# A change to a kernel

A Trainium2 kernel in raw Bass. Each change is traced through the code before it is run; then its result is given, and at the end why.

## The inputs

From the reference program:

~~~python
D_MODEL = 1024
BATCH = 1
SEQ = 256
DEPTH = 2
CONV_WIDTH = 512
CONV_K = 3
MLA_HEADS = 8
MLA_NOPE = 64
MLA_ROPE = 32
MLA_V = 64
MLA_Q_RANK = 256
MLA_KV_RANK = 128
ROPE_THETA = 10000.0
SB_HEADS = 8
SB_HEAD_DIM = 64
SB_WIDTH = SB_HEADS * SB_HEAD_DIM
Q_BLOCK = 128
N_BRANCHES = 3
OFF_CONV = 0
OFF_CQ = OFF_CONV + 3 * CONV_WIDTH
OFF_CKV = OFF_CQ + MLA_Q_RANK
OFF_KR = OFF_CKV + MLA_KV_RANK
OFF_SB = OFF_KR + MLA_ROPE
OFF_GATE = OFF_SB + 3 * SB_WIDTH
IN_COLS = OFF_GATE + N_BRANCHES * D_MODEL
N_GROUPS = 4
EXPERTS_PER_GROUP = 8
N_EXPERTS = N_GROUPS * EXPERTS_PER_GROUP
TOP_K_IN_GROUP = 2
D_EXPERT = 256
EPS = 1e-6
kernel_name = "hybrid_conv_mla_stickbreak_hiermoe"
_drawn_inputs = setup_inputs
def setup_inputs(seed: int = 0) -> dict:
    key = jax.random.key(seed)
    ks = jax.random.split(key, 24)
    f32 = jnp.float32
    def nrm(k, shape, fan_in):
        return jax.random.normal(k, shape, f32) * (fan_in ** -0.5)
    def gain(k, shape):
        return 1.0 + 0.02 * jax.random.normal(k, shape, f32)
    x = jax.random.normal(ks[0], (BATCH, SEQ, D_MODEL), f32)
    offsets = jax.random.randint(ks[1], (BATCH, 1), 0, 4096, dtype=jnp.int32)
    positions = offsets + jnp.arange(SEQ, dtype=jnp.int32)[None, :]
    return {
        "x": x,
        "positions": positions,
        "attn_norm": gain(ks[2], (DEPTH, D_MODEL)),
        "w_in": nrm(ks[3], (DEPTH, D_MODEL, IN_COLS), D_MODEL),
        "b_gate": 0.02 * jax.random.normal(ks[4], (DEPTH, N_BRANCHES * D_MODEL), f32),
        "conv_w": nrm(ks[5], (DEPTH, CONV_K, CONV_WIDTH), CONV_K),
        "w_out_conv": nrm(ks[6], (DEPTH, CONV_WIDTH, D_MODEL), CONV_WIDTH),
        "q_norm": gain(ks[7], (DEPTH, MLA_Q_RANK)),
        "kv_norm": gain(ks[8], (DEPTH, MLA_KV_RANK)),
        "w_uq": nrm(ks[9], (DEPTH, MLA_Q_RANK, MLA_HEADS * (MLA_NOPE + MLA_ROPE)), MLA_Q_RANK),
        "w_ukv": nrm(ks[10], (DEPTH, MLA_KV_RANK, MLA_HEADS * (MLA_NOPE + MLA_V)), MLA_KV_RANK),
        "w_out_mla": nrm(ks[11], (DEPTH, MLA_HEADS * MLA_V, D_MODEL), MLA_HEADS * MLA_V),
        "w_out_sb": nrm(ks[12], (DEPTH, SB_WIDTH, D_MODEL), SB_WIDTH),
        "w_o": nrm(ks[13], (DEPTH, D_MODEL, D_MODEL), D_MODEL),
        "ffn_norm": gain(ks[14], (DEPTH, D_MODEL)),
        "w_router_group": nrm(ks[15], (DEPTH, D_MODEL, N_GROUPS), D_MODEL),
        "b_router_group": 0.01 * jax.random.normal(ks[16], (DEPTH, N_GROUPS), f32),
        "w_router_expert": nrm(ks[17], (DEPTH, D_MODEL, N_EXPERTS), D_MODEL),
        "b_router_expert": 0.01 * jax.random.normal(ks[18], (DEPTH, N_EXPERTS), f32),
        "w_exp_gate": nrm(ks[19], (DEPTH, N_EXPERTS, D_MODEL, D_EXPERT), D_MODEL),
        "w_exp_up": nrm(ks[20], (DEPTH, N_EXPERTS, D_MODEL, D_EXPERT), D_MODEL),
        "w_exp_down": nrm(ks[21], (DEPTH, N_EXPERTS, D_EXPERT, D_MODEL), D_EXPERT),
        "final_norm": gain(ks[22], (D_MODEL,)),
    }
def setup_inputs(seed=0):
    import zlib
    import numpy as np
    out = dict(_drawn_inputs(seed))
    spreads = {}
    factors = {'b_gate': 3.22,
     'q_norm': 4.971,
     'kv_norm': 4.221,
     'b_router_group': 14.88,
     'b_router_expert': 2.678,
     'final_norm': 7.974}
    for name, (base, spread) in spreads.items():
        noise = np.random.default_rng([zlib.crc32(name.encode()), seed]).standard_normal(out[name].shape)
        drawn = base * np.exp(spread * noise) if base else spread * noise
        out[name] = __import__('jax').numpy.asarray(drawn.astype(out[name].dtype))
    for name, factor in factors.items():
        out[name] = (out[name] * factor).astype(out[name].dtype)
    return out
~~~

## The kernel

This version passes the check below. Parts that the changes do not touch are left out, as marked.

~~~python
from contextlib import ExitStack
import numpy as np
import concourse.bass as bass
from concourse import mybir
F32 = mybir.dt.float32
I32 = mybir.dt.int32
ALU = mybir.AluOpType
ACT = mybir.ActivationFunctionType
AX = mybir.AxisListType
P = 128
D = 1024
T = 256
TT = T // P
DC = D // P
DEPTH = 2
CW = 512
CB = CW // P
H = 8
NOPE, ROPE, VD = 64, 32, 64
QK = NOPE + ROPE
HALF = ROPE // 2
QR, KVR = 256, 128
SBD = 64
LAT = QR + KVR + ROPE
OFF_HC, OFF_BG, OFF_CG = 0, CW, 2 * CW
OFF_LAT = 3 * CW
OFF_SB = OFF_LAT + LAT
OFF_GATE = OFF_SB + 3 * CW
IN_COLS = OFF_GATE + 3 * D
NG, EPG = 4, 8
E = NG * EPG
FE = 256
FC = FE // P
SLOTS = 64
PAIRS = E // 2
OCTS = E // 8
EPS = 1e-6
NEG = -1e30
AREA = 21700
RING = 5
MAGIC = 1.5 * 2.0 ** 23
TWO_PI = 2.0 * np.pi
# ... lines 43 to 45 left out
PI_LOW = 3.1415925
INS = ["x", "positions", "attn_norm", "w_in", "b_gate", "conv_w", "w_out_conv", "q_norm", "kv_norm",
# ... lines 48 to 51 left out
    def __init__(self):
        self.jobs = {}
        self.n = 0
        self.freed = {"dve": 0, "act": 0}
        self.last = [None] * 8
        self.at = 0
    def add(self, key, by, banks=8):
        bank = self.at % banks
        self.at += 1
        self.place(key, by, bank)
    def place(self, key, by, bank, before=None):
        self.n += 1
        self.freed[by] += 1
        self.jobs[key] = (self.n, bank, by, self.freed[by], before if before else self.last[bank])
        self.last[bank] = key
def place_of(h):
    return (h % 2) * (H // 2) + h // 2
def head_at(place):
    return 2 * (place % (H // 2)) + place // (H // 2)
# ... lines 71 to 117 left out
        before = [p.last[4 + j] for j in range(4)]
# ... lines 119 to 143 left out
def unit_end(name, l, i):
    if name in ("qs", "ks", "vs", "lat", "hc", "bg", "cg"):
        return (name, l, 1)
    if name == "gate":
        return ("gate", l, i // 2, 2 * (i % 2) + 1)
    if name == "wy":
        return ("y", l, i, 3)
    if name == "wo":
        return ("wo", l, 3)
    if name == "gu":
        return ("gu", l, i // 2)
    return ("down", l, i, 1)
def build(nc, A, freqs_d, out_d):
# ... lines 157 to 160 left out
    with ExitStack() as ctx:
        def sb(name, shape, dt=F32):
            return ctx.enter_context(nc.sbuf_tensor(name, shape, dt))
        def sem(name):
            return ctx.enter_context(nc.semaphore(name))
        bank = [ctx.enter_context(nc.psum_tensor(f"bank{i}", [P, 512], F32)) for i in range(8)]
        ring = sb("ring", [P, RING, 4096])
        xs = sb("xs", [P, TT, D])
        xn = sb("xn", [P, TT, D])
        hT = sb("hT", [P, DC, T])
# ... lines 171 to 179 left out
        ident = sb("ident", [P, P])
        low = sb("low", [P, P])
        upx = sb("upx", [P, P])
        ones = sb("ones", [P, P])
# ... lines 184 to 196 left out
        nst = sb("nst", [P, 8, 8])
# ... lines 198 to 200 left out
        def cut(*shape, back=None):
            if back is not None:
                at[0] = back
            n = int(np.prod(shape))
            a = area[:, at[0]:at[0] + n]
            at[0] += n
            assert at[0] <= AREA, at[0]
            if len(shape) == 2:
                a = a.rearrange("p (a b) -> p a b", b=shape[1])
            elif len(shape) == 3:
                a = a.rearrange("p (a b c) -> p a b c", b=shape[1], c=shape[2])
            elif len(shape) == 4:
                a = a.rearrange("p (a b c d) -> p a b c d", b=shape[1], c=shape[2], d=shape[3])
            return a
# ... lines 215 to 238 left out
        PW = [cut(2, 8, SLOTS), cut(2, 8, SLOTS)]
        xe = [cut(DC, 512), cut(DC, 512)]
        gus = cut(2, 512)
        aT = cut(2, 2, 4, P)
        yS = cut(2, D)
        sS = cut(2, T)
        lg = cut(2, NG + E)
        lge = cut(2, E)
        r4 = cut(8, 2, NG)
        r8 = cut(10, 2, EPG)
        r1 = cut(12, 2)
        member = cut(2, E)
        comb = cut(2, E)
        rk = cut(2, E)
        pe_done = sem("pe_done")
        dve_freed = sem("dve_freed")
        act_freed = sem("act_freed")
        dve_step = sem("dve_step")
        act_step = sem("act_step")
        freed = {"dve": dve_freed, "act": act_freed}
        landed = [sem(f"unit_landed{i}") for i in range(RING)]
        consts_made = sem("consts_made")
        iota_made = sem("iota_made")
        x_landed = sem("x_landed")
        once_landed = sem("once_landed")
        small_landed = [sem(f"small_landed{l}") for l in range(DEPTH)]
        final_landed = sem("final_landed")
# ... lines 266 to 282 left out
        exp_ready = sem("exp_ready")
        pn_ready = sem("pn_ready")
        sig_ready = sem("sig_ready")
        sig_used = sem("sig_used")
        merged_ready = sem("merged_ready")
        rt_a = sem("rt_a")
        rt_b = sem("rt_b")
        member_ready = sem("member_ready")
        p_ready = sem("p_ready")
        pw_ready = sem("pw_ready")
        eg_ready = sem("eg_ready")
        out_stored = sem("out_stored")
        w_in, w_o = A["w_in"], A["w_o"]
        w_y = {0: A["w_out_conv"], 1: A["w_out_mla"], 2: A["w_out_sb"]}
        col0 = {"qs": OFF_SB, "ks": OFF_SB + CW, "vs": OFF_SB + 2 * CW, "lat": OFF_LAT,
                "hc": OFF_HC, "bg": OFF_BG, "cg": OFF_CG}
        def slot(name, l, i=0):
            return unit_of[(name, l, i)] % RING
        def cols_unit(name, l, i=0):
            w = LAT if name == "lat" else 512
            return ring[:, slot(name, l, i), 0:DC * w].rearrange("p (c n) -> p c n", c=DC)
        def rows_unit(name, l, i):
            return ring[:, slot(name, l, i), :].rearrange("p (c n) -> p c n", c=4)
        def gu_unit(l, e):
            return ring[:, slot("gu", l, e), :].rearrange("p (g c n) -> p g c n", g=2, c=DC)
        def dn_unit(l, pr):
            return ring[:, slot("dn", l, pr), :].rearrange("p (e c n) -> p e c n", e=2, c=FC)
        def wait_unit(eng, name, l, i=0):
            n = unit_of[(name, l, i)]
            eng.wait_ge(landed[n % RING], 32 * (n // RING + 1))
        def wait_pe(eng, *key):
            eng.wait_ge(pe_done, jobs[key][0])
        def wait_read(eng, *key):
            _, _, by, value, _ = jobs[key]
            eng.wait_ge(freed[by], value)
        def B(*key):
            return bank[jobs[key][1]]
        block = ctx.enter_context(nc.Block())
        @block.sync
        def _(sp):
            sp.dma_start(xs[:], A["x"].rearrange("b (t p) d -> p (b t) d", p=P)).then_inc(x_landed, 16)
            with nc.allow_non_contiguous_dma("small transposed vectors"):
                sp.dma_start(pos_i[:], A["positions"].rearrange("b (t p) -> p (b t)", p=P)).then_inc(once_landed, 16)
            sp.dma_start(frq[:], freqs_d.partition_broadcast(P)).then_inc(once_landed, 16)
            for n, (name, l, i) in enumerate(units):
                first_of_layer = name == "qs"
                if first_of_layer:
                    if l:
                        wait_pe(sp, "kv", l - 1, 3)
                        wait_pe(sp, "route", l - 1)
                        wait_read(sp, "route", l - 1)
                        wait_read(sp, "gate", l - 1, 1, 3)
                        wait_read(sp, "gather", l - 1, OCTS - 1, 6)
                        wait_read(sp, "gather", l - 1, OCTS - 1, 7)
                    s = small_landed[l]
                    with nc.allow_non_contiguous_dma("small transposed vectors"):
                        sp.dma_start(gains[:, 0, :], A["attn_norm"][l].rearrange("(p c) -> p c", c=DC)).then_inc(s, 16)
                        sp.dma_start(gains[:, 1, :], A["ffn_norm"][l].rearrange("(p c) -> p c", c=DC)).then_inc(s, 16)
                        sp.dma_start(lgain[:, 0:2], A["q_norm"][l].rearrange("(c p) -> p c", p=P)).then_inc(s, 16)
                        sp.dma_start(lgain[:, 2:3], A["kv_norm"][l].rearrange("(c p) -> p c", p=P)).then_inc(s, 16)
                        sp.dma_start(nbg[:], A["b_gate"][l].rearrange("(c p) -> p c", p=P)).then_inc(s, 16)
                        for k in range(3):
                            sp.dma_start(cw[:, k, :], A["conv_w"][l, k].rearrange("(c p) -> p c", p=P)).then_inc(s, 16)
                    sp.dma_start(rbias[:, 0:NG], A["b_router_group"][l].partition_broadcast(P)).then_inc(s, 16)
                    sp.dma_start(rbias[:, NG:], A["b_router_expert"][l].partition_broadcast(P)).then_inc(s, 16)
                    sp.dma_start(wr[:, :, 0:NG], A["w_router_group"][l].rearrange("(p c) n -> p c n", c=DC)).then_inc(s, 16)
                    sp.dma_start(wr[:, :, NG:], A["w_router_expert"][l].rearrange("(p c) n -> p c n", c=DC)).then_inc(s, 16)
                    sp.dma_start(wuq[:], A["w_uq"][l].rearrange("(c p) n -> p c n", p=P)).then_inc(s, 16)
                    sp.dma_start(wukv[:], A["w_ukv"][l]).then_inc(s, 16)
                if n >= RING:
                    wait_pe(sp, *unit_end(*units[n - RING]))
                s = landed[n % RING]
                if name in col0 or name == "gate":
                    c0 = OFF_GATE + 512 * i if name == "gate" else col0[name]
                    dst = cols_unit(name, l, i)
                    src = w_in[l].rearrange("(p c) n -> p c n", c=DC)[:, :, c0:c0 + dst.shape[2]]
                    for hh in range(2):
                        sp.dma_start(dst[:, 4 * hh:4 * hh + 4, :], src[:, 4 * hh:4 * hh + 4, :]).then_inc(s, 16)
                elif name in ("wy", "wo"):
                    src = w_o[l, CW * i:CW * (i + 1), :] if name == "wo" else w_y[i][l]
                    src = src.rearrange("(c p) n -> p c n", p=P)
                    dst = rows_unit(name, l, i)
                    for hh in range(2):
                        sp.dma_start(dst[:, 2 * hh:2 * hh + 2, :], src[:, 2 * hh:2 * hh + 2, :]).then_inc(s, 16)
                elif name == "gu":
                    dst = gu_unit(l, i)
                    for g, w in enumerate(("w_exp_gate", "w_exp_up")):
                        sp.dma_start(dst[:, g, :, :], A[w][l, i].rearrange("(p c) n -> p c n", c=DC)).then_inc(s, 16)
                else:
                    dst = dn_unit(l, i)
                    for j in range(2):
                        sp.dma_start(dst[:, j, :, :], A["w_exp_down"][l, 2 * i + j].rearrange("(p c) n -> p c n", c=FC)).then_inc(s, 16)
            wait_pe(sp, "gather", DEPTH - 1, OCTS - 1, DC - 1)
            sp.dma_start(fgain, A["final_norm"].partition_broadcast(P)).then_inc(final_landed, 16)
            sp.wait_ge(xn_ready, 2 * DEPTH * TT + 2)
            sp.dma_start(out_d.rearrange("b (t p) d -> p (b t) d", p=P), xs[:]).then_inc(out_stored, 16)
            sp.wait_ge(out_stored, 16)
        @block.gpsimd
        def _(pool):
            n = [0]
            def step(ins):
                n[0] += 1
                ins.then_inc(consts_made, 1)
                pool.wait_ge(consts_made, n[0])
            for t, v in ((ident, 0.0), (low, 1.0), (upx, 1.0), (ones, 1.0), (mneg, 0.0), (tneg, 0.0), (tkeep, -1.0)):
                step(nc.gpsimd.memset(t[:], v))
            def fill(t, op, mult, stepv, value):
                step(nc.gpsimd.affine_select(out=t[:], in_=t[:], compare_op=op, fill=value, base=0,
                                             pattern=[[stepv, P]], channel_multiplier=mult))
            fill(ident, ALU.not_equal, 1, -1, 1.0)
            fill(low, ALU.is_ge, 1, -1, 0.0)
            fill(upx, ALU.is_gt, -1, 1, 0.0)
            fill(mneg, ALU.is_ge, 1, -1, NEG)
            fill(tneg, ALU.is_gt, -1, 1, NEG)
            fill(tkeep, ALU.is_gt, -1, 1, 0.0)
            nc.gpsimd.iota(iot_i[:], [[1, SLOTS]], base=0, channel_multiplier=0).then_inc(iota_made, 1)
            CONSTS[0] = n[0]
            for l in range(DEPTH):
                pool.wait_ge(p_ready, 2 * l + 2)
                for o in range(OCTS):
                    if o >= 2:
                        wait_pe(pool, "sT", l, 4 * o - 5)
                    for t in range(TT):
                        nc.gpsimd.tensor_tensor(PW[o % 2][:, t, :, :], Ps[:, t, 8 * o:8 * o + 8, :],
                                                comb[:, t, 8 * o:8 * o + 8].unsqueeze(2).to_broadcast([P, 8, SLOTS]),
                                                ALU.mult).then_inc(pw_ready, 1)
        @block.tensor
        def _(pe):
            def begin(*key):
                before = jobs[key][4]
                if before:
                    wait_read(pe, *before)
                return B(*key)
            def blocks(name, l, unit, i, key, j):
                ps = begin(*key)
                w = cols_unit(unit, l, i)
                for b in range(2):
                    c0 = (2 * j + b) * P % 512
                    for c in range(DC):
                        mm = pe.matmul(ps[:, b * T:(b + 1) * T], w[:, c, c0:c0 + P], hT[:, c, :],
                                       start=c == 0, stop=c == DC - 1)
                mm.then_inc(pe_done, 1)
            def natural(name, l, t):
                ps = begin(name, l, t)
                w = cols_unit(name, l)
                for c in range(DC):
                    mm = pe.matmul(ps[:, 0:w.shape[2]], hT[:, c, t * P:(t + 1) * P], w[:, c, :],
                                   start=c == 0, stop=c == DC - 1)
                mm.then_inc(pe_done, 1)
            def turn_x(name, l, n):
                pe.wait_ge(xn_ready, TT * n + TT)
                for j in range(4):
                    ps = begin(name, l, j)
                    for cc in range(2):
                        for t in range(TT):
                            c = 2 * j + cc
                            mm = pe.transpose(ps[:, (2 * cc + t) * P:(2 * cc + t + 1) * P],
                                              xn[:, t, c * P:(c + 1) * P], ident[:])
                    mm.then_inc(pe_done, 1)
            def gate_and_y(l, b, src):
                for j in range(4):
# ... lines 444 to 450 left out
                    for bb in range(2):
                        m = 2 * j + bb
                        for c in range(CB):
                            mm = pe.matmul(ps[:, bb * T:(bb + 1) * T], w[:, c, m * P:(m + 1) * P], src[:, c, :],
                                           start=c == 0, stop=c == CB - 1)
                    mm.then_inc(pe_done, 1)
            pe.wait_ge(consts_made, CONSTS_N)
            for l in range(DEPTH):
# ... lines 459 to 543 left out
                for j in range(6):
# ... lines 545 to 548 left out
                    for i in range(per):
                        mm = pe.matmul(ps[:, i * nk:(i + 1) * nk], qT[0:QK, h0 + i, t * P:(t + 1) * P],
                                       kT[0:QK, h0 + i, 0:nk], start=True, stop=True)
                    mm.then_inc(pe_done, 1)
                wait_read(pe, "pvs", l, 1)
                gate_and_y(l, 2, osT)
                pe.wait_ge(pn_ready, l + 1)
                for j in range(6):
                    ps = begin("pT", l, j)
                    for i in range(4):
                        h = 4 * (j % 2) + i
                        src = (z1[:, h, :], z0[:, h, 0:P], z0[:, h, P:T])[j // 2]
                        mm = pe.transpose(ps[:, i * P:(i + 1) * P], src, ident[:])
                    mm.then_inc(pe_done, 1)
                wait_read(pe, "pT", l, 4)
                wait_read(pe, "pT", l, 5)
                for j in range(2):
                    ps = begin("pvm", l, j)
                    for i in range(4):
# ... lines 568 to 570 left out
                        mm = pe.matmul(o[:, P:T], vn[:, 1, h * VD:(h + 1) * VD], pt1[:, h, :], start=False, stop=True)
                    mm.then_inc(pe_done, 1)
                wait_read(pe, "pvm", l, 1)
                gate_and_y(l, 1, omT)
# ... lines 575 to 578 left out
                for j in range(4):
                    ps = begin("wo", l, j)
                    t, hh = j // 2, j % 2
                    for c in range(DC):
                        w = rows_unit("wo", l, c // 4)
                        mm = pe.matmul(ps[:, :], mT[:, c, t * P:(t + 1) * P], w[:, c % 4, hh * 512:(hh + 1) * 512],
                                       start=c == 0, stop=c == DC - 1)
                    mm.then_inc(pe_done, 1)
                turn_x("tr2", l, 2 * l + 1)
                wait_read(pe, "tr2", l, 2)
                wait_read(pe, "tr2", l, 3)
                ps = begin("route", l)
                for t in range(TT):
                    for c in range(DC):
                        mm = pe.matmul(ps[:, t * 64:t * 64 + NG + E], hT[:, c, t * P:(t + 1) * P], wr[:, c, :],
                                       start=c == 0, stop=c == DC - 1)
                mm.then_inc(pe_done, 1)
                pe.wait_ge(member_ready, l + 1)
                ps = begin("rank", l)
                pe.matmul(ps[:, 0:E], upx[:], member[:, 0, :], start=True, stop=True)
                pe.matmul(ps[:, E:2 * E], ones[:], member[:, 0, :], start=True, stop=False)
                pe.matmul(ps[:, E:2 * E], upx[:], member[:, 1, :], start=False, stop=True).then_inc(pe_done, 1)
                pe.wait_ge(p_ready, 2 * l + 2)
                def gather(o):
                    for c in range(DC):
                        ps = begin("gather", l, o, c)
                        for t in range(TT):
                            mm = pe.matmul(ps[:, :], xn[:, t, c * P:(c + 1) * P],
                                           Ps[:, t, 8 * o:8 * o + 8, :], start=t == 0, stop=t == TT - 1)
                        mm.then_inc(pe_done, 1)
                for o in range(OCTS):
                    gather(o)
                    wait_read(pe, "gather", l, o, DC - 2)
                    wait_read(pe, "gather", l, o, DC - 1)
                    for pr in range(4 * o, 4 * o + 4):
# ... lines 614 to 616 left out
                        for t in range(TT):
                            mm = pe.transpose(ps[:, t * P:(t + 1) * P], PW[o % 2][:, t, 2 * pr - 8 * o:2 * pr - 8 * o + 2, :], ident[:])
                        mm.then_inc(pe_done, 1)
                        wait_unit(pe, "gu", l, 2 * pr)
                        wait_unit(pe, "gu", l, 2 * pr + 1)
                        ps = begin("gu", l, pr)
                        for c in range(DC):
                            for g in range(2):
                                for e in range(2):
                                    s = (2 * pr + e) % 8 * SLOTS
                                    mm = pe.matmul(ps[e * SLOTS:(e + 1) * SLOTS, g * FE:(g + 1) * FE],
                                                   x_e[:, c, s:s + SLOTS], gu_unit(l, 2 * pr + e)[:, g, c, :],
                                                   start=c == 0 and g == 0, stop=c == DC - 1,
                                                   skip_group_check=True)
                        mm.then_inc(pe_done, 1)
                        wait_read(pe, "gu", l, pr)
                        ps = begin("guT", l, pr)
                        for g in range(2):
                            for c in range(FC):
                                mm = pe.transpose(ps[:, (FC * g + c) * P:(FC * g + c + 1) * P],
                                                  gus[:, pr % 2, g * FE + c:(g + 1) * FE:FC], ident[:])
                        mm.then_inc(pe_done, 1)
                        wait_read(pe, "guT", l, pr)
                        wait_unit(pe, "dn", l, pr)
                        for hh in range(2):
                            ps = begin("down", l, pr, hh)
                            for c in range(FC):
                                for e in range(2):
                                    mm = pe.matmul(ps[e * SLOTS:(e + 1) * SLOTS, :],
                                                   aT[:, pr % 2, c, 3, e * SLOTS:(e + 1) * SLOTS],
                                                   dn_unit(l, pr)[:, e, c, hh * 512:(hh + 1) * 512],
                                                   start=c == 0, stop=c == FC - 1, skip_group_check=True)
                            mm.then_inc(pe_done, 1)
                        wait_read(pe, "down", l, pr, 0)
                        wait_read(pe, "down", l, pr, 1)
                        wait_read(pe, "sT", l, pr)
                        for j in range(4):
                            if pr == 0:
                                begin("moe", l, j)
                            t, hh = j // 2, j % 2
                            mm = pe.matmul(B("moe", l, j)[:, :], sS[:, pr % 2, t * P:(t + 1) * P],
                                           yS[:, pr % 2, hh * 512:(hh + 1) * 512],
                                           start=pr == 0, stop=pr == PAIRS - 1, skip_group_check=True)
                            if pr == PAIRS - 1:
                                mm.then_inc(pe_done, 1)
        @block.scalar
        def _(act):
            steps = [0]
            reads = [0]
            def link(ins):
                steps[0] += 1
                ins.then_inc(act_step, 1)
                act.wait_ge(act_step, steps[0])
            def done(ins, *key):
                reads[0] += 1
                assert jobs[key][2:4] == ("act", reads[0]), key
                ins.then_inc(act_freed, 1)
            def rms(n, parts, width, signal):
                for src, junk, k in parts:
                    last = act.activation(junk, src, ACT.Square, accum_out=nst[:, n, k:k + 1])
                link(last)
                for a, b, w in width:
                    last = act.activation(nst[:, n + 1, a:b], nst[:, n, a:b], ACT.Ln, scale=1.0 / w, bias=epst[:, 0:1])
                link(last)
                k = width[-1][1]
                act.activation(nst[:, n + 2, 0:k], nst[:, n + 1, 0:k], ACT.Exp, scale=-0.5).then_inc(signal, 1)
            def norm_x():
                rms(0, [(xs[:, t, :], xn[:, t, :], t) for t in range(TT)], [(0, TT, D)], ss_ready)
            def copy_pair(name, l, dst, scale=1.0):
                for j in range(2):
                    wait_pe(act, name, l, j)
                    done(act.activation(dst[:, 2 * j:2 * j + 2, :], B(name, l, j)[:, :], ACT.Copy, scale=scale), name, l, j)
            def turned(name, l, g):
                for j in (1, 3):
                    wait_pe(act, name, l, j)
                    for cc in range(2):
                        c = 2 * j + cc
                        ins = act.activation(hT[:, c, :], B(name, l, j)[:, cc * T:(cc + 1) * T], ACT.Copy,
                                             scale=gains[:, g, c:c + 1])
                    done(ins, name, l, j)
            def gates(l, b):
                for j in range(4):
                    n = 12 * l + 4 * (0, 2, 1)[b] + j
                    wait_pe(act, "gate", l, b, j)
                    if n >= 2:
                        act.wait_ge(sig_used, n - 1)
                    for bb in range(2):
                        c = 8 * b + 2 * j + bb
                        ins = act.activation(sig[:, n % 2, bb * T:(bb + 1) * T], B("gate", l, b, j)[:, bb * T:(bb + 1) * T],
                                             ACT.Exp, scale=-1.0, bias=nbg[:, c:c + 1])
                    done(ins, "gate", l, b, j)
# ... lines 708 to 712 left out
            for l in range(DEPTH):
# ... lines 714 to 738 left out
                act.wait_ge(arg_ready, l + 1)
                act.activation(l0[:, :, :], z0[:, :, :], ACT.Exp).then_inc(a_ready, 1)
                act.activation(l1[:, :, :], z1[:, :, :], ACT.Exp).then_inc(a_ready, 1)
                for j in range(4):
                    t, hh = j // 2, j % 2
# ... lines 744 to 758 left out
                act.activation(z1[:, :, :], z1[:, :, :], ACT.Exp)
                act.activation(z0[:, :, :], z0[:, :, :], ACT.Exp).then_inc(exp_ready, 1)
                gates(l, 2)
                for j in (1, 3, 5):
# ... lines 763 to 769 left out
                act.activation(r4[:, 1, :, :], r4[:, 0, :, :], ACT.Exp)
                act.activation(r1[:, 4, :], r1[:, 3, :], ACT.Exp).then_inc(rt_b, 1)
                for o in range(OCTS):
                    for c in range(1, DC, 2):
                        wait_pe(act, "gather", l, o, c)
                        done(act.activation(xe[o % 2][:, c, :], B("gather", l, o, c)[:, :], ACT.Copy,
                                            scale=gains[:, 1, c:c + 1]), "gather", l, o, c)
                    for pr in range(4 * o, 4 * o + 4):
                        wait_pe(act, "sT", l, pr)
                        done(act.activation(sS[:, pr % 2, :], B("sT", l, pr)[:, 0:T], ACT.Copy), "sT", l, pr)
                        wait_pe(act, "gu", l, pr)
                        done(act.activation(gus[:, pr % 2, :], B("gu", l, pr)[:, :], ACT.Copy), "gu", l, pr)
                        wait_pe(act, "guT", l, pr)
                        act.activation(aT[:, pr % 2, :, 0, :], B("guT", l, pr)[:, 0:FC * P], ACT.Exp,
                                       scale=-1.0).then_inc(eg_ready, 1)
                        wait_pe(act, "down", l, pr, 0)
                        done(act.activation(yS[:, pr % 2, 0:512], B("down", l, pr, 0)[:, :], ACT.Copy), "down", l, pr, 0)
            act.wait_ge(x_ready, 2 * DEPTH)
            rms(0, [(xs[:, t, :], hT[:, 4 * t:4 * t + 4, :], t) for t in range(TT)], [(0, TT, D)], ss_ready)
        @block.vector
        def _(dve):
            steps = [0]
            reads = [0]
            def link(ins):
                steps[0] += 1
                ins.then_inc(dve_step, 1)
                dve.wait_ge(dve_step, steps[0])
            def done(ins, *key):
                reads[0] += 1
                assert jobs[key][2:4] == ("dve", reads[0]), key
                ins.then_inc(dve_freed, 1)
            def newton(n, width):
                k = width[-1][1]
                for a, b, w in width:
                    last = dve.tensor_scalar(nst[:, n + 1, a:b], nst[:, n, a:b], 1.0 / w, EPS, ALU.mult, ALU.add)
                link(last)
                link(dve.tensor_tensor(nst[:, n + 1, 0:k], nst[:, n + 1, 0:k], nst[:, n + 2, 0:k], ALU.mult))
                link(dve.tensor_tensor(nst[:, n + 1, 0:k], nst[:, n + 1, 0:k], nst[:, n + 2, 0:k], ALU.mult))
                link(dve.tensor_scalar(nst[:, n + 1, 0:k], nst[:, n + 1, 0:k], -0.5, 1.5, ALU.mult, ALU.add))
                link(dve.tensor_tensor(nst[:, n + 2, 0:k], nst[:, n + 1, 0:k], nst[:, n + 2, 0:k], ALU.mult))
            def norm_x(n):
                dve.wait_ge(ss_ready, n + 1)
                newton(0, [(0, TT, D)])
                for t in range(TT):
                    dve.tensor_scalar(xn[:, t, :].rearrange("q (c p) -> q p c", c=DC), xs[:, t, :].rearrange("q (p c) -> q p c", c=DC),
                                      nst[:, 2, t:t + 1], None, ALU.mult).then_inc(xn_ready, 1)
            def turned(name, l, g):
                for j in (0, 2):
                    wait_pe(dve, name, l, j)
                    for cc in range(2):
                        c = 2 * j + cc
                        ins = dve.tensor_scalar(hT[:, c, :], B(name, l, j)[:, cc * T:(cc + 1) * T],
                                                gains[:, g, c:c + 1], None, ALU.mult)
                    done(ins, name, l, j)
            def rotate(x1, x2, t, n):
                c = cosn[:, t, :].unsqueeze(1).to_broadcast([P, n, HALF])
                s = sinn[:, t, :].unsqueeze(1).to_broadcast([P, n, HALF])
                r = [rope_t[:, i, 0:n, :] for i in range(4)]
                dve.tensor_tensor(r[0], x1, c, ALU.mult)
                dve.tensor_tensor(r[1], x2, s, ALU.mult)
                dve.tensor_tensor(r[2], x2, c, ALU.mult)
                link(dve.tensor_tensor(r[3], x1, s, ALU.mult))
                dve.tensor_tensor(x1, r[0], r[1], ALU.subtract)
                last = dve.tensor_tensor(x2, r[2], r[3], ALU.add)
                return last
# ... lines 835 to 885 left out
            for l in range(DEPTH):
# ... lines 887 to 994 left out
                dve.wait_ge(dve_freed, reads[0])
                dve.tensor_copy(nst[:, 6, 0:1], nst[:, 6, 1:2]).then_inc(x_ready, 1)
                norm_x(2 * l + 1)
                turned("tr2", l, 1)
# ... lines 999 to 1002 left out
                def bc(a, n):
                    return a.unsqueeze(2).to_broadcast([P, TT, n])
                def first_of(dst, at, top, n, tmp):
                    link(dve.tensor_tensor(tmp, at, bc(top, n), ALU.is_equal))
                    link(dve.tensor_tensor(tmp, tmp, countdown[n], ALU.mult))
                    link(dve.tensor_reduce(r1[:, 11, :], tmp, AX.X, ALU.max))
                    link(dve.tensor_tensor(dst, tmp, bc(r1[:, 11, :], n), ALU.is_equal))
# ... lines 1010 to 1031 left out
                dve.wait_ge(rt_b, l + 1)
                link(dve.tensor_reduce(r1[:, 5, :], r4[:, 1, :, :], AX.X, ALU.add))
                link(dve.tensor_scalar(r1[:, 6, :], r1[:, 4, :], 1.0, None, ALU.add))
                link(dve.tensor_tensor(r1[:, 7, :], r1[:, 5, :], r1[:, 6, :], ALU.mult))
                link(dve.reciprocal(r1[:, 8, :], r1[:, 7, :]))
                link(dve.tensor_tensor(r8[:, 7, :, :], r8[:, 5, :, :], bc(r1[:, 4, :], EPG), ALU.mult))
                link(dve.tensor_tensor(r8[:, 7, :, :], r8[:, 7, :, :], r8[:, 2, :, :], ALU.add))
                link(dve.tensor_tensor(r8[:, 8, :, :], r8[:, 7, :, :], bc(r1[:, 8, :], EPG), ALU.mult))
                for g in range(NG):
                    last = dve.tensor_tensor(comb[:, :, EPG * g:EPG * (g + 1)], r8[:, 8, :, :], bc(r4[:, 2, :, g], EPG), ALU.mult)
                link(last)
                wait_pe(dve, "rank", l)
                done(dve.scalar_tensor_tensor(out=rk[:, :, :], in0=B("rank", l)[:, 0:TT * E].rearrange("p (t n) -> p t n", t=TT),
                                              scalar=1.0, in1=member[:, :, :], op0=ALU.add, op1=ALU.mult), "rank", l)
                dve.wait_ge(dve_freed, reads[0])
                link(dve.tensor_scalar(rk[:, :, :], rk[:, :, :], -1.0, None, ALU.add))
                for t in range(TT):
                    dve.tensor_tensor(Ps[:, t, :, :], iot[:, :].unsqueeze(1).to_broadcast([P, E, SLOTS]),
                                      rk[:, t, :].unsqueeze(2).to_broadcast([P, E, SLOTS]), ALU.is_equal).then_inc(p_ready, 1)
                for o in range(OCTS):
                    for c in range(0, DC, 2):
                        wait_pe(dve, "gather", l, o, c)
                        done(dve.tensor_scalar(xe[o % 2][:, c, :], B("gather", l, o, c)[:, :], gains[:, 1, c:c + 1], None, ALU.mult),
                             "gather", l, o, c)
                    for pr in range(4 * o, 4 * o + 4):
                        a = aT[:, pr % 2, :, :, :]
                        ps = B("guT", l, pr)[:, :].rearrange("p (g c s) -> p g c s", g=2, c=FC)
                        dve.wait_ge(eg_ready, PAIRS * l + pr + 1)
                        link(dve.tensor_scalar(a[:, :, 0, :], a[:, :, 0, :], 1.0, None, ALU.add))
                        link(dve.reciprocal(a[:, :, 1, :], a[:, :, 0, :]))
                        link(dve.tensor_tensor(a[:, :, 2, :], a[:, :, 1, :], ps[:, 0, :, :], ALU.mult))
                        done(dve.tensor_tensor(a[:, :, 3, :], a[:, :, 2, :], ps[:, 1, :, :], ALU.mult), "guT", l, pr)
                        wait_pe(dve, "down", l, pr, 1)
                        done(dve.tensor_copy(yS[:, pr % 2, 512:D], B("down", l, pr, 1)[:, :]), "down", l, pr, 1)
                for j in range(4):
                    t, hh = j // 2, j % 2
                    wait_pe(dve, "moe", l, j)
                    m = xs[:, t, hh * 512:(hh + 1) * 512]
                    done(dve.tensor_tensor(m, m, B("moe", l, j)[:, :], ALU.add), "moe", l, j)
                dve.wait_ge(dve_freed, reads[0])
                dve.tensor_copy(nst[:, 6, 0:1], nst[:, 6, 1:2]).then_inc(x_ready, 1)
            dve.wait_ge(ss_ready, 2 * DEPTH + 1)
            newton(0, [(0, TT, D)])
            dve.wait_ge(final_landed, 16)
            for t in range(TT):
                dve.scalar_tensor_tensor(out=xs[:, t, :], in0=xs[:, t, :], scalar=nst[:, 2, t:t + 1], in1=fgain,
                                         op0=ALU.mult, op1=ALU.mult).then_inc(xn_ready, 1)
SMALL = 14
CONSTS_N = 13
CONSTS = [0]
def turned_probs(eng, l, j, done, wait_pe, B, pt0, pt1, by):
    wait_pe(eng, "pT", l, j)
    h0 = 4 * (j % 2)
    dst = (pt0[:, h0:h0 + 4, 0:P], pt0[:, h0:h0 + 4, P:T], pt1[:, h0:h0 + 4, :])[j // 2]
    src = B("pT", l, j)[:, :].rearrange("p (h q) -> p h q", h=4)
    if by == "act":
        done(eng.activation(dst, src, ACT.Copy), "pT", l, j)
    else:
        done(eng.tensor_copy(dst, src), "pT", l, j)
def kernel(**inputs):
# ... lines 1092 to 1095 left out
    for name in INS:
        a = np.ascontiguousarray(inputs[name])
        arrays[f"in_{name}"] = a
        aps[name] = nc.dram_tensor(f"in_{name}", a.shape, mybir.dt.from_np(a.dtype), kind="ExternalInput").ap()
    freqs = (np.float32(10000.0) ** (-np.arange(HALF, dtype=np.float32) / np.float32(HALF))).astype(np.float32)
    arrays["in_freqs"] = freqs
    freqs_d = nc.dram_tensor("in_freqs", freqs.shape, F32, kind="ExternalInput").ap()
    out_d = nc.dram_tensor("out_x", (1, T, D), F32, kind="ExternalOutput").ap()
# ... lines 1104 to 1107 left out
~~~

## The check

Each version is built for the chip and then run in the instruction-level simulator with its race detector on. The run must end, and the outputs must be finite and agree with the reference within bounds. A version can fail by a data race, a semaphore race, a deadlock, NaN or inf, wrong values, a read of memory that it has not written, or a refusal by the build. The simulator fills memory that was never written with NaN and refuses most reads of bytes that still belong to an earlier tile.

## Change 1, to the kernel above

~~~diff
--- before.py
+++ after.py
@@ -250,6 +250,15 @@
         member = cut(2, E)
         comb = cut(2, E)
         rk = cut(2, E)
+        over = cut(2, E)
+        ocol = cut(2, 2)
+        og = [xe[0].rearrange("p c n -> p (c n)"), xe[1].rearrange("p c n -> p (c n)")]
+        o_gu = og[0].rearrange("p (g c n) -> p g c n", g=2, c=DC)
+        o_dn = og[1][:, 0:FC * D].rearrange("p (c n) -> p c n", c=FC)
+        o_e = gus
+        o_a = yS[:, 0, 0:TT * FE].rearrange("p (t n) -> p t n", t=TT)
+        o_aT = yS[:, 1, 0:FC * T].rearrange("p (c n) -> p c n", c=FC)
+        flag_i = sb("flag_i", [P, DEPTH], I32)
         pe_done = sem("pe_done")
         dve_freed = sem("dve_freed")
         act_freed = sem("act_freed")
@@ -292,6 +301,10 @@
         pw_ready = sem("pw_ready")
         eg_ready = sem("eg_ready")
         out_stored = sem("out_stored")
+        flag_ready = sem("flag_ready")
+        o_landed, o_gu_done, o_exp, o_act, o_turned, o_copied, o_y, o_used, o_step = (
+            [sem(f"{n}{l}") for l in range(DEPTH)] for n in
+            ("o_landed", "o_gu_done", "o_exp", "o_act", "o_turned", "o_copied", "o_y", "o_used", "o_step"))
         w_in, w_o = A["w_in"], A["w_o"]
         w_y = {0: A["w_out_conv"], 1: A["w_out_mla"], 2: A["w_out_sb"]}
         col0 = {"qs": OFF_SB, "ks": OFF_SB + CW, "vs": OFF_SB + 2 * CW, "lat": OFF_LAT,
@@ -406,6 +419,14 @@
                         nc.gpsimd.tensor_tensor(PW[o % 2][:, t, :, :], Ps[:, t, 8 * o:8 * o + 8, :],
                                                 comb[:, t, 8 * o:8 * o + 8].unsqueeze(2).to_broadcast([P, 8, SLOTS]),
                                                 ALU.mult).then_inc(pw_ready, 1)
+                pool.wait_ge(flag_ready, l + 1)
+                with pool.If(pool.value_load(flag_i[0:1, l:l + 1], min_val=0, max_val=1) != 0):
+                    wait_pe(pool, "moe", l, 3)
+                    with pool.Fori(0, E, 1) as e:
+                        pool.wait_ge(o_used[l], e)
+                        for g, w in enumerate(("w_exp_gate", "w_exp_up")):
+                            pool.dma_start(o_gu[:, g, :, :], A[w][l, bass.ds(e, 1)].rearrange("e (p c) n -> p (e c) n", c=DC)).then_inc(o_landed[l], 16)
+                        pool.dma_start(o_dn, A["w_exp_down"][l, bass.ds(e, 1)].rearrange("e (p c) n -> p (e c) n", c=FC)).then_inc(o_landed[l], 16)
         @block.tensor
         def _(pe):
             def begin(*key):
@@ -597,7 +618,9 @@
                 ps = begin("rank", l)
                 pe.matmul(ps[:, 0:E], upx[:], member[:, 0, :], start=True, stop=True)
                 pe.matmul(ps[:, E:2 * E], ones[:], member[:, 0, :], start=True, stop=False)
-                pe.matmul(ps[:, E:2 * E], upx[:], member[:, 1, :], start=False, stop=True).then_inc(pe_done, 1)
+                pe.matmul(ps[:, E:2 * E], upx[:], member[:, 1, :], start=False, stop=True)
+                pe.matmul(ps[:, 2 * E:3 * E], ones[:], member[:, 0, :], start=True, stop=False)
+                pe.matmul(ps[:, 2 * E:3 * E], ones[:], member[:, 1, :], start=False, stop=True).then_inc(pe_done, 1)
                 pe.wait_ge(p_ready, 2 * l + 2)
                 def gather(o):
                     for c in range(DC):
@@ -659,6 +682,31 @@
                                            start=pr == 0, stop=pr == PAIRS - 1, skip_group_check=True)
                             if pr == PAIRS - 1:
                                 mm.then_inc(pe_done, 1)
+                pe.wait_ge(flag_ready, l + 1)
+                with pe.If(pe.value_load(flag_i[0:1, l:l + 1], min_val=0, max_val=1) != 0):
+                    for key in (("moe", l, 3), ("down", l, PAIRS - 1, 0)):
+                        wait_read(pe, *key)
+                    with pe.Fori(0, E, 1) as e:
+                        pe.wait_ge(o_landed[l], 48 * e + 48)
+                        pe.wait_ge(o_used[l], e)
+                        for t in range(TT):
+                            for c in range(DC):
+                                mm = pe.matmul(bank[t][:, :], hT[:, c, t * P:(t + 1) * P], o_gu[:, :, c, :],
+                                               start=c == 0, stop=c == DC - 1)
+                            mm.then_inc(o_gu_done[l], 1)
+                        pe.wait_ge(o_act[l], 2 * e + 2)
+                        for c in range(FC):
+                            for t in range(TT):
+                                mm = pe.transpose(bank[2][:, (TT * c + t) * P:(TT * c + t + 1) * P],
+                                                  o_a[:, t, c:FE:FC], ident[:])
+                        mm.then_inc(o_turned[l], 1)
+                        pe.wait_ge(o_copied[l], e + 1)
+                        for t in range(TT):
+                            for hh in range(2):
+                                for c in range(FC):
+                                    mm = pe.matmul(bank[4 + 2 * t + hh][:, :], o_aT[:, c, t * P:(t + 1) * P],
+                                                   o_dn[:, c, hh * 512:(hh + 1) * 512], start=c == 0, stop=c == FC - 1)
+                        mm.then_inc(o_y[l], 1)
         @block.scalar
         def _(act):
             steps = [0]
@@ -784,6 +832,14 @@
                                        scale=-1.0).then_inc(eg_ready, 1)
                         wait_pe(act, "down", l, pr, 0)
                         done(act.activation(yS[:, pr % 2, 0:512], B("down", l, pr, 0)[:, :], ACT.Copy), "down", l, pr, 0)
+                act.wait_ge(flag_ready, l + 1)
+                with act.If(act.value_load(flag_i[0:1, l:l + 1], min_val=0, max_val=1) != 0):
+                    with act.Fori(0, E, 1) as e:
+                        for t in range(TT):
+                            act.wait_ge(o_gu_done[l], 2 * e + t + 1)
+                            act.activation(o_e[:, 0, t * FE:(t + 1) * FE], bank[t][:, 0:FE], ACT.Exp, scale=-1.0).then_inc(o_exp[l], 1)
+                        act.wait_ge(o_turned[l], e + 1)
+                        act.activation(o_aT[:, :, :], bank[2][:, :], ACT.Copy).then_inc(o_copied[l], 1)
             act.wait_ge(x_ready, 2 * DEPTH)
             rms(0, [(xs[:, t, :], hT[:, 4 * t:4 * t + 4, :], t) for t in range(TT)], [(0, TT, D)], ss_ready)
         @block.vector
@@ -1041,10 +1097,15 @@
                     last = dve.tensor_tensor(comb[:, :, EPG * g:EPG * (g + 1)], r8[:, 8, :, :], bc(r4[:, 2, :, g], EPG), ALU.mult)
                 link(last)
                 wait_pe(dve, "rank", l)
+                link(dve.tensor_reduce(nst[:, 6, 4:5], B("rank", l)[:, TT * E:TT * E + E], AX.X, ALU.max))
+                link(dve.tensor_scalar(nst[:, 6, 5:6], nst[:, 6, 4:5], float(SLOTS), None, ALU.is_gt))
+                dve.tensor_copy(flag_i[:, l:l + 1], nst[:, 6, 5:6]).then_inc(flag_ready, 1)
                 done(dve.scalar_tensor_tensor(out=rk[:, :, :], in0=B("rank", l)[:, 0:TT * E].rearrange("p (t n) -> p t n", t=TT),
                                               scalar=1.0, in1=member[:, :, :], op0=ALU.add, op1=ALU.mult), "rank", l)
                 dve.wait_ge(dve_freed, reads[0])
                 link(dve.tensor_scalar(rk[:, :, :], rk[:, :, :], -1.0, None, ALU.add))
+                dve.scalar_tensor_tensor(out=over[:, :, :], in0=rk[:, :, :], scalar=float(SLOTS), in1=comb[:, :, :],
+                                         op0=ALU.is_ge, op1=ALU.mult)
                 for t in range(TT):
                     dve.tensor_tensor(Ps[:, t, :, :], iot[:, :].unsqueeze(1).to_broadcast([P, E, SLOTS]),
                                       rk[:, t, :].unsqueeze(2).to_broadcast([P, E, SLOTS]), ALU.is_equal).then_inc(p_ready, 1)
@@ -1069,6 +1130,29 @@
                     m = xs[:, t, hh * 512:(hh + 1) * 512]
                     done(dve.tensor_tensor(m, m, B("moe", l, j)[:, :], ALU.add), "moe", l, j)
                 dve.wait_ge(dve_freed, reads[0])
+                with dve.If(dve.value_load(flag_i[0:1, l:l + 1], min_val=0, max_val=1) != 0):
+                    with dve.Fori(0, E, 1) as e:
+                        for t in range(TT):
+                            a = o_e[:, 0, t * FE:(t + 1) * FE]
+                            b = o_e[:, 1, t * FE:(t + 1) * FE]
+                            dve.wait_ge(o_exp[l], 2 * e + t + 1)
+                            dve.tensor_scalar(a, a, 1.0, None, ALU.add).then_inc(o_step[l], 1)
+                            dve.wait_ge(o_step[l], 7 * e + 3 * t + 1)
+                            dve.reciprocal(b, a).then_inc(o_step[l], 1)
+                            dve.wait_ge(o_step[l], 7 * e + 3 * t + 2)
+                            dve.tensor_tensor(a, b, bank[t][:, 0:FE], ALU.mult).then_inc(o_step[l], 1)
+                            dve.wait_ge(o_step[l], 7 * e + 3 * t + 3)
+                            dve.tensor_tensor(o_a[:, t, :], a, bank[t][:, FE:2 * FE], ALU.mult).then_inc(o_act[l], 1)
+                        dve.tensor_copy(ocol[:, 0, :], over[:, :, bass.ds(e, 1)].rearrange("p t e -> p (t e)")).then_inc(o_step[l], 1)
+                        dve.wait_ge(o_step[l], 7 * e + 7)
+                        dve.wait_ge(o_y[l], e + 1)
+                        for t in range(TT):
+                            for hh in range(2):
+                                m = xs[:, t, hh * 512:(hh + 1) * 512]
+                                ins = dve.scalar_tensor_tensor(out=m, in0=bank[4 + 2 * t + hh][:, :], scalar=ocol[:, 0, t:t + 1],
+                                                               in1=m, op0=ALU.mult, op1=ALU.add)
+                        ins.then_inc(o_used[l], 1)
+                    dve.wait_ge(o_used[l], E)
                 dve.tensor_copy(nst[:, 6, 0:1], nst[:, 6, 1:2]).then_inc(x_ready, 1)
             dve.wait_ge(ss_ready, 2 * DEPTH + 1)
             newton(0, [(0, TT, D)])
~~~

### Trace

1. The diff, hunk by hunk.
 - Area cuts: `over` (2x32) and `ocol` (2x2) after `rk`. Aliases: `og` over `xe`, `o_gu`, `o_dn`, `o_e` over `gus`, `o_a` over `yS` row 0, `o_aT` over `yS` row 1. New tensor `flag_i` [P, 2] int32.
 - Semaphores: `flag_ready`, and nine names times DEPTH.
 - Pool: flag wait, `If`, loop of three DMAs per expert.
 - PE: two more matmuls into "rank" columns 64:96, then a conditional loop on banks 0, 1, 2, 4 to 7.
 - ACT: conditional loop on banks 0 to 2.
 - DVE: reduce, compare and copy into `flag_i`, write of `over`, then a conditional loop updating `xs`.

2. Space. The printed cuts from `PW` to `rk` take 2048 + 8192 + 1024 + 2048 + 2048 + 512 + 72 + 64 + 64 + 160 + 24 + 3*64 = 16448 elements. `Ps` is cut earlier, 2*32*64 = 4096 if placed directly before, giving 20544. The new cuts add 64 + 4, giving 20612 against AREA 21700. The cut starting point is in left-out lines, so the sum is conditional, with 1088 elements to spare. The area tensor itself does not grow; `flag_i` needs 8 bytes per partition. The whole SBUF total cannot be formed. Nineteen new semaphores join several dozen, against the 256 on the core, of which some are reserved.

3. Rank bank. Does a new `start=True` harm earlier sums? Sequence: 0:32 is one closed matmul; 32:64 gets start, then accumulate, closed; 64:96 gets start, then accumulate. The Trainium skill's PSUM page says a starting matmul clears bits over the whole 2 KiB bank but leaves data. Both earlier groups are complete when the third starts, so nothing later accumulates into them. Columns 64:96 are 96*4 = 384 bytes, inside the bank. The increment of `pe_done` moved to the last matmul, still one, so `jobs` numbering holds. Matmuls complete in program order, so the increment covers all five.

4. Flag values. `ones` times both halves of `member` gives every partition the full count per expert. `wait_pe(dve, "rank", l)` precedes `link(dve.tensor_reduce(... TT * E:TT * E + E ...))`, which reads 64:96, [P,32] to [P,1]. The compare is linked, then the copy casts to int32 and raises `flag_ready` once per layer: 1, then 2. Readers wait for l + 1. Is the bank released early? The `done` on "rank" sits on the later `scalar_tensor_tensor`, and the reduce was already waited for, so it is released after all reads.

5. Scratch bytes. `nst[:, 6, 4:5]` and `5:6` sit in row 6, whose printed uses are columns 0 and 1. The printed rms and newton calls use rows 0 to 2. Another norm in left-out lines could use other rows; its arguments are not shown. Extra `link` calls change only the Python-counted `dve_step`, whose printed waits are all generated by `link`.

6. DVE's own load has no `flag_ready` wait: `dve.value_load(flag_i[0:1, l:l + 1])`. Is the copy ordered before it? After the copy come `done` on "rank" and `dve.wait_ge(dve_freed, reads[0])`, then dozens of waited links and the moe `dve_freed` wait directly before the load. VectorE is a strict FIFO and a later instruction's completion has been waited for; the copy precedes it on the same engine. The load is covered. Column 1 in layer 1 is a different word from column 0, so a slow reader of column 0 meets no write.

7. `over`. It reads `rk` after the linked subtraction and `comb` after its link. A nonmember has rk = -1, giving 0; rank 64 and above gives the combining weight. `is_ge` then `mult` is legal, both inputs SBUF and on the same partitions. Could the bytes belong to an attention tensor still being read? The write follows "rank" on PE, which follows attention's matmuls in PE order, and ACT's pT and z work was waited for by PE. The next layer's norm follows `x_ready`, raised by a later DVE instruction. The attention cuts are left out, so this rests on those printed chains. `fgain` is likewise defined in left-out lines, ahead of `PW`; its placement is not shown.

8. Is the branch taken? Ps has 64 slots per expert: `iot` compares 0 to 63. A token of rank 64 or more would be dropped in the version before, and that version agrees with the reference. 256 tokens times 2 picks over 32 experts averages 16. The scaled group bias is about 0.15 and expert bias about 0.03, against logits of order 1. Counts above 64 are very unlikely, so flag = 0 in both layers and all four engines skip together.

9. The branch still has to build, and is checked by hand. DMA: three times 16 = 48 per expert; PE waits for 48, 96 at e = 1, 1536 at e = 31. Pool issues expert e only after `o_used >= e`, so increments from two experts do not mix. `o_gu` and `o_dn` overwrite `xe` after "moe" 3, when all xe readers are done.

10. Loop counters on DVE: `o_step` at e = 0 is 1, 2, 3 for t = 0, 4, 5, 6 for t = 1, then 7; at e = 1 it starts at 8 = 7 + 1; at e = 31 it ends at 224. `o_act` reaches 2e + 2, `o_exp` 2e + 2, `o_copied` e + 1, `o_y` e + 1. PE waits `o_used >= e` before rewriting banks 0, 1 and 4 to 7. ACT's next Exp into `o_e` follows `o_gu_done`, itself after that wait. Bank 2 is rewritten after ACT's copy. No cycle appears.

11. Operand shapes. The moving operand `o_gu[:, :, c, :]` is 2x256 = 512 columns, one bank. `o_a[:, t, c:FE:FC]` gives 128 columns and matches the down weight layout `(p c)`. DVE products read one PSUM input each. DMAs go HBM to SBUF from Pool with a register offset. Two rearranges merge a size-1 dimension, `"e (p c) n -> p (e c) n"` and `"p t e -> p (t e)"`; whether the builder takes that merge, and the `If`, `Fori` and register-valued waits, is not shown. This is the residual build doubt.

12. After the skipped branch, Pool, PE and ACT have only the satisfied `flag_ready` wait. DVE goes on to the `x_ready` copy with the moe adds already waited for. Nothing hangs, and xs values are those of the version before.

13. Weighing. No certain fault was found. The riskiest new access is DVE's load of `flag_i`, closed by `dve.wait_ge(dve_freed, reads[0])` before it. Remaining doubts are the build of the dynamic section and left-out cuts. The forecast is a pass, with refusal by the build as the main alternative.

Verdict before the run: it passes the check (chance of passing: 80 in 100).

### Result

The version passed the check.

## Why change 1 passed

A near version failed with a data race:

~~~text
RaceCondition: Single-core race (core 0)
WRITE(flag_i) without proper synchronization with prior op READ(flag_i) which is Pool_sequencer instruction #39, but this WRITE is only synchronized with Pool_sequencer instructions through #38.
Prior Instruction I-533 :  PL TensorLoad wait:S[flag_ready]>=1 out=[R[Pool_tmp_load_flag_i_532]] in=[dt.int32@flag_i_set:[[1, 1], [1, 1]]] 
Current Instruction I-6616 : DVE TensorCopy wait:S[dve_step]>=261 out=[dt.int32@flag_i_set:[[1, 128], [1, 1]]] in=[dt.float32@nst_set+53:[[64, 128], [1, 1]]]  update:S[flag_ready]++1
~~~

From that version to this one (the hunks that bear on the fault; 3 others are left out):

~~~diff
--- before.py
+++ after.py
@@ -259,5 +259,5 @@
         o_a = yS[:, 0, 0:TT * FE].rearrange("p (t n) -> p t n", t=TT)
         o_aT = yS[:, 1, 0:FC * T].rearrange("p (c n) -> p c n", c=FC)
-        flag_i = sb("flag_i", [P, 1], I32)
+        flag_i = sb("flag_i", [P, DEPTH], I32)
         pe_done = sem("pe_done")
         dve_freed = sem("dve_freed")
@@ -421,5 +421,5 @@
                                                 ALU.mult).then_inc(pw_ready, 1)
                 pool.wait_ge(flag_ready, l + 1)
-                with pool.If(pool.value_load(flag_i[0:1, 0:1], min_val=0, max_val=1) != 0):
+                with pool.If(pool.value_load(flag_i[0:1, l:l + 1], min_val=0, max_val=1) != 0):
                     wait_pe(pool, "moe", l, 3)
                     with pool.Fori(0, E, 1) as e:
@@ -1100,5 +1100,5 @@
                 link(dve.tensor_reduce(nst[:, 6, 4:5], B("rank", l)[:, TT * E:TT * E + E], AX.X, ALU.max))
                 link(dve.tensor_scalar(nst[:, 6, 5:6], nst[:, 6, 4:5], float(SLOTS), None, ALU.is_gt))
-                dve.tensor_copy(flag_i[:], nst[:, 6, 5:6]).then_inc(flag_ready, 1)
+                dve.tensor_copy(flag_i[:, l:l + 1], nst[:, 6, 5:6]).then_inc(flag_ready, 1)
                 done(dve.scalar_tensor_tensor(out=rk[:, :, :], in0=B("rank", l)[:, 0:TT * E].rearrange("p (t n) -> p t n", t=TT),
                                               scalar=1.0, in1=member[:, :, :], op0=ALU.add, op1=ALU.mult), "rank", l)
~~~

The riskiest access is the one-word flag, which is written once per layer and read by four engines. Pool reads it last in its layer-0 pass: after the `PW` products it does `pool.wait_ge(flag_ready, l + 1)` and then `pool.value_load`. With the branch skipped, nothing printed after that load signals DVE before the layer-1 flag write. `flag_ready` orders each write before the other engines' reads, but not a read before the next write.

The near version had one column, `sb("flag_i", [P, 1], I32)`, written by `tensor_copy(flag_i[:], ...)` in both layers. Its message names the pair: Pool's TensorLoad I-533, which waits for `flag_ready` >= 1, and the DVE TensorCopy I-6616. DVE was ordered with the Pool sequencer only through #38, and the load was #39. The likely source of that partial order is `pw_ready`, through PE; the wait for it is not printed.

This version allocates `[P, DEPTH]`, writes `flag_i[:, l:l + 1]`, and Pool loads `flag_i[0:1, l:l + 1]`. Layer 1 writes another word, so the missing order no longer matters. The deciding rule, that a write needs order with prior reads of the same bytes, comes from the message. The separate columns are in the code. The Trainium skill's architecture page likewise calls unsynced concurrent access to the same memory a real hazard.

On a chip. No chip run of this version is shown, and a pass in the simulator leaves that open.

The trace in hindsight. The forecast was right. Step 6 decided it: "a slow reader of column 0 meets no write". It did not say which reader is slow; the near run shows Pool. Two statements are false. Step 3 says columns 64:96 are 384 bytes; they are 32*4 = 128 bytes and end at byte 384, so they are still inside the bank. Step 13 says "The riskiest new access is DVE's load of `flag_i`"; that load is ordered by DVE's own waits, while the access that broke when the column was shared is Pool's load, closed by `l:l + 1`. The recounted numbers hold: 16448, 20612, 19 semaphores, 1536 and 224. The build doubt of step 11 and the space doubt of step 2 are settled for this build. Steps 2, 5 and 7 leaned on left-out lines. Step 8's untaken branch is an estimate; whether the conditional loops ran is not shown.

To carry over. When a change adds a flag that several engines load once per layer, check for each reader what orders its load before the next layer's write; a wait for the writer's semaphore does not, and one column per layer removes the need.
